# A change to a kernel

A Trainium2 kernel in raw Bass. Each change is traced through the code before it is run; then its result is given, and at the end why.

## The inputs

From the reference program:

~~~python
D_MODEL = 1024
BATCH = 1
SEQ = 128
DEPTH = 4
DEC_BATCH = 1
DEC_SEQ = 256
PAST_LEN = 128
GRID_W = 64
N_MIXERS = 4
N_LAYERS_POOL = (DEPTH + 3) // 4
N_LAYERS_SSD = (DEPTH + 2) // 4
N_LAYERS_CONV = (DEPTH + 1) // 4
N_LAYERS_ATTN = DEPTH // 4
N_MOD = 6
EPS = 1e-6
POOL_WINDOWS = (2, 4, 8, 16)
POOL_GROUP = D_MODEL // len(POOL_WINDOWS)
SSD_D_INNER = 2 * D_MODEL
SSD_HEAD_DIM = 64
SSD_HEADS = SSD_D_INNER // SSD_HEAD_DIM
SSD_GROUPS = 8
SSD_STATE = 128
SSD_CONV = 3
SSD_CHUNK = 128
SSD_GN = SSD_GROUPS * SSD_STATE
SSD_CONV_DIM = SSD_D_INNER + 2 * SSD_GN
SSD_IN_DIM = SSD_D_INNER + SSD_CONV_DIM + 2 * SSD_HEADS
CONF_KERNEL = 31
ATTN_HEADS = 8
ATTN_KV_HEADS = 2
ATTN_HEAD_DIM = 128
ROPE_THETA = 10000.0
Q_BLOCK = 128
FFN_DIM = 2816
FFN_CONV = 3
kernel_name = 'hybrid_diffusion_prefix_trunk_step'
~~~

The reference program's inputs, by name, type and shape:

~~~text
x_prompt: float32 [1, 128, 1024]
x_sample: float32 [1, 256, 1024]
state_ssd: float32 [1, 1, 2, 32, 64, 128]
cache_k: float32 [1, 1, 128, 2, 128]
cache_v: float32 [1, 1, 128, 2, 128]
c: float32 [1, 1024]
c_ctx: float32 [1024]
w_mod: float32 [4, 1024, 6144]
b_mod: float32 [4, 6144]
norm_g: float32 [4, 4, 1024]
pool_w: float32 [1, 4, 256, 256]
pool_scale: float32 [1, 1024]
ssd_w_in: float32 [1, 1024, 6208]
ssd_conv_w: float32 [1, 3, 4096]
ssd_conv_b: float32 [1, 4096]
ssd_dt_bias: float32 [1, 2, 32]
ssd_a_log: float32 [1, 2, 32]
ssd_d: float32 [1, 2, 32]
ssd_norm_g: float32 [1, 2048]
ssd_w_out: float32 [1, 2048, 1024]
conf_w_in: float32 [1, 1024, 2048]
conf_b_in: float32 [1, 2048]
conf_dw: float32 [1, 31, 1024]
conf_dw_b: float32 [1, 1024]
conf_ln_g: float32 [1, 1024]
conf_ln_b: float32 [1, 1024]
conf_w_out: float32 [1, 1024, 1024]
conf_b_out: float32 [1, 1024]
attn_w_qkv: float32 [1, 1024, 1536]
attn_q_g: float32 [1, 128]
attn_k_g: float32 [1, 128]
attn_w_o: float32 [1, 1024, 1024]
ffn_w_in: float32 [4, 1024, 5632]
ffn_dw: float32 [4, 3, 5632]
ffn_dw_b: float32 [4, 5632]
ffn_w_out: float32 [4, 2816, 1024]
~~~

## The kernel

This version passes the check below. Parts that the changes do not touch are left out, as marked.

~~~python
from contextlib import ExitStack
import numpy as np
import concourse.bass as bass
from concourse import mybir
F32 = mybir.dt.float32
F32R = mybir.dt.float32r
BF16 = mybir.dt.bfloat16
ALU = mybir.AluOpType
ACT = mybir.ActivationFunctionType
AX = mybir.AxisListType
P = 128
D = 1024
KD = D // P
CTX, LAT = 128, 256
LAT0 = CTX + 1
COLS = CTX + 1 + LAT + 1
AT = [0, LAT0, LAT0 + P]
# ... lines 18 to 25 left out
WINDOWS = (2, 4, 8, 16)
REACHED = P + max(WINDOWS) // 2
POOL_W = LAT0 + 2 * REACHED
POOL_LAT = [(LAT0, LAT0), (LAT0 + REACHED, COLS - REACHED)]
POOL_DEPTH = 4
# ... lines 31 to 39 left out
SCAN_SLOTS = SCAN_LAG + 1
C_SLOTS = 3
# ... lines 42 to 52 left out
QUARTER = 4
LANES = P // QUARTER
TAP_GROUPS = -(-TAPS31 // QUARTER)
# ... lines 56 to 62 left out
CONVOLVED_AT = [at - REACH for at in CGAP_AT]
LN_AT = [CONVOLVED_AT[0], CONVOLVED_AT[1], CONVOLVED_AT[1] + P]
LN_ORDER = [0, 1, *range(CONV_DVE, KD - 1), 2]
C_TAPS = CONV_DVE * TAPS31
C_BIN = C_TAPS + CONV_PE * QUARTER * TAP_GROUPS
C_DWB, C_LNG, C_LNB, C_ALL = (C_BIN + k * KD for k in (2, 3, 4, 5))
AH, AKV, AD = 8, 2, 128
REP = AH // AKV
PAST = 128
# ... lines 72 to 77 left out
SLOTS = 4
WIDE = 1024
# ... lines 80 to 82 left out
SHIFT0, SCALE0, GATE0, SHIFT1, SCALE1, GATE1 = range(6)
MOD_ORDER = [[SCALE0, SHIFT0, GATE0, SCALE1, SHIFT1, GATE1]] + [
    [SCALE0, SHIFT0, GATE0, SHIFT1, SCALE1, GATE1]] * (DEPTH - 1)
MOD_PIECES = 4
# ... lines 87 to 92 stand in the diff
MOD_SLOTS = 9
MOD_BYTES = 8 * D
MOD_BANK_COLS = 256
class Linear:
# ... lines 97 to 112 left out
        s.n0, s.conv0 = n, conv
# ... lines 114 to 121 left out
def mod_plan():
    total = 6 * DEPTH
    phases = [list(range(START_VECTORS))]
    while phases[-1][-1] + 1 < total:
        first = phases[-1][-1] + 1
        phases.append(list(range(first, min(first + END_VECTORS, total))))
    slot, uses, before, last, count = [], [], [], {}, {}
# ... lines 129 to 140 left out
def build_trunk(nc, a, out):
    lin, order, owner, dve_at = plan()
    phases, mod_slot, mod_uses, mod_before = mod_plan()
    chunks = len(owner)
    with ExitStack() as ctx:
        def sb(name, shape, dt=F32, stack=ctx):
            return stack.enter_context(nc.sbuf_tensor(name, shape, dt))
        def sem(name):
            return ctx.enter_context(nc.semaphore(name))
# ... lines 150 to 152 left out
        h_hi = sb("h_hi", [P, KD, COLS], F32R)
        with ExitStack() as part:
            under_h_lo = sb("under_h_lo", [P, KD, COLS], F32, part)
        h_lo = sb("h_lo", [P, KD, COLS], F32R)
# ... lines 157 to 166 left out
        w_hi = sb("w_hi", [P, SLOTS, WIDE], F32R)
        w_lo = sb("w_lo", [P, SLOTS, WIDE], F32R)
# ... lines 169 to 271 left out
        pool_sums = flat_wk[:, 0:len(WINDOWS) * COLS].rearrange("p (g n) -> p g n", g=len(WINDOWS))
        pooled_v = [flat_stage[:, k * 512:k * 512 + COLS] for k in range(POOL_DEPTH)]
# ... lines 274 to 282 left out
        state1 = [[under_h_lo[:, 2 * k + d, AT[1]:AT[1] + GW] for d in range(2)] for k in range(2)]
# ... lines 284 to 289 left out
        ln_inv = flat_stage[:, 512:515]
        pair = [ctx.enter_context(nc.psum_tensor(f"pair{i}", [P, 1024], F32)) for i in range(4)]
        def bank(i):
            return pair[i // 2][:, i % 2 * 512:(i % 2 + 1) * 512]
# ... lines 294 to 300 stand in the diff
            return h_rows[:, 0, :] if (t, c) == (0, 2) else wk[:, event(t, c) % 2, :]
# ... lines 302 to 308 stand in the diff
        cond_loaded = sem("cond_loaded")
        x_loaded = sem("x_loaded")
        vectors_loaded = sem("vectors_loaded")
        pool_loaded = sem("pool_loaded")
# ... lines 313 to 319 left out
        w_used = sem("w_used")
        mod_loaded = [sem(f"mod_loaded{i}") for i in range(MOD_SLOTS)]
        mod_used = sem("mod_used")
        mod_read = sem("mod_read")
        mod_done = sem("mod_done")
        coef_ready = sem("coef_ready")
# ... lines 326 to 331 left out
        sums_copied = sem("sums_copied")
        gate_spread = sem("gate_spread")
        gate_copied = sem("gate_copied")
        pooled_scaled = sem("pooled_scaled")
# ... lines 336 to 338 left out
        out_done = sem("out_done")
# ... lines 340 to 355 left out
        pooled_lo = sem("pooled_lo")
# ... lines 357 to 455 left out
        def stage_free(engine, e):
            if e >= 2:
                t, c = divmod(e - 2, 3)
                engine.wait_ge(h_lo_pool, lows_on_pool(t))
# ... lines 460 to 466 stand in the diff
        def tile_there(engine, m):
            if m >= CONV_DVE:
                engine.wait_ge(pe_conv, m - CONV_DVE + 1)
# ... lines 470 to 479 left out
        def wait_out(engine, t, c):
            if c < 2:
                engine.wait_ge(out_done, 2 * t + c + 1)
            else:
                engine.wait_ge(w_used, lin[OUT[t]].n0 + lin[OUT[t]].chunks)
# ... lines 485 to 500 left out
                    yield h, c, 3 * h + c
        def first_piece(n):
            return MOD_PIECES * phases[n][0]
# ... lines 504 to 511 stand in the diff
            if s < 2:
                return mod_raw[:, s, :]
            if n <= 1:
                return mod_more[:, s - 2, :]
            if n == 3:
                tile, at = mod_y[s - 2]
                return tile[:, at, :]
# ... lines 519 to 533 left out
        def _(sp):
            done = [0]
            def load_mod(p):
                if mod_before[p] is not None:
                    sp.wait_ge(mod_used, mod_before[p] + 1)
                i, j = divmod(p, MOD_PIECES)
                l = i // 6
                sp.dma_start(mod_tile(p), a["w_mod"][l, MOD_ORDER[l][i % 6], j]).then_inc(mod_loaded[mod_slot[p]], 16)
            def load_to(n):
                while done[0] < n:
                    m = done[0]
                    s = owner[m]
                    if m >= SLOTS:
                        sp.wait_ge(w_low_pool, m - SLOTS + 1)
                        sp.wait_ge(w_low_dve, dve_at[m - SLOTS])
                    sp.dma_start(raw[:, m % SLOTS, 0:s.width], a[s.name][m - s.n0]).then_inc(w_loaded[m % SLOTS], 16)
                    done[0] += 1
# ... lines 551 to 569 left out
            load_to(2)
            for p in range(2 * MOD_PIECES, 3 * MOD_PIECES):
                load_mod(p)
            sp.dma_start(rowc[:, :], a["pool_scale"].broadcast_to([P, D])).then_inc(pool_scale_loaded, 16)
            for p in range(3 * MOD_PIECES, MOD_PIECES * START_VECTORS):
                load_mod(p)
            load_to(4)
            load_ends(0, *range(MOD_PIECES))
            for to, name in ((taps, "taps"), (ssd_taps, "ssd_taps"), (dt_rows, "dt_rows"), (ssd_cols, "ssd_cols")):
                sp.dma_start(to[tuple(slice(None) for _ in to.shape)], a[name]).then_inc(tables_loaded, 16)
            load_to(lin["ffn_in0"].n0 + SLOTS)
            load_ends(0, MOD_PIECES, MOD_PIECES + 1)
            def scan_traffic():
                for g in range(GROUPS):
# ... lines 584 to 586 left out
                    else:
                        sp.wait_ge(h_lo_dve, lows_on_dve(1, 2))
                        sp.wait_ge(mod_used, end_pieces(1)[-1] + 1)
# ... lines 590 to 598 left out
            def g_read(i):
                return (MOD_BYTES * (i + 1) - 1) // (8 * COLS)
            for n, s in enumerate(order[1:], 1):
                if s.name.startswith("ffn_in"):
# ... lines 603 to 609 stand in the diff
                        load_ends(t, 0, 1)
                        load_to(s.n0 + 13)
                    load_gate(t)
                    load_to(s.n0 + s.chunks)
                    if t == 1:
                        load_ends(t, 0, 1)
                elif s.name.startswith("ffn_out"):
                    l = int(s.name[-1])
                    t = 2 * l + 1
                    for k in range(s.chunks):
                        load_to(s.n0 + k + 1)
                        if t < 7:
# ... lines 622 to 624 left out
                            for i in range(6):
                                if k == min(g_read(i) + 7, KF - 1):
                                    sp.wait_ge(w_used, s.n0 + g_read(i) + 1)
                                    load_ends(t, 2 + i)
                    if t < 7:
                        load_to(order[n + 1].n0 + SLOTS)
                        load_ends(t, *range(MOD_SLOTS, 12))
                elif s.name == "ssd_out":
                    load_to(s.n0 + SLOTS)
# ... lines 634 to 636 left out
                    load_to(s.n0 + 13)
                    sp.wait_ge(w_used, s.n0 + 6)
                    load_ends(2, 2, 7)
                    load_to(s.n0 + s.chunks)
                    sp.wait_ge(y_lo_ready, KI)
                    load_ends(2, 4, 5, 6)
                    sp.wait_ge(w_used, s.n0 + 11)
# ... lines 644 to 690 left out
        def _(pool):
            done = [0]
            def low_to(n):
                while done[0] < min(n, chunks):
                    m = done[0]
                    w = low_split(owner[m])
                    pool.wait_ge(w_rounded, m + 1)
                    pool.tensor_tensor(w_lo[:, m % SLOTS, 0:w], raw[:, m % SLOTS, 0:w],
                                       w_hi[:, m % SLOTS, 0:w].bitcast(F32), ALU.subtract).then_inc(w_low_pool, 1)
                    done[0] += 1
            def unit_low(t, c):
                e, cols = event(t, c), slice(AT[c], AT[c] + P)
# ... lines 703 to 757 left out
            def conf_pool():
                n0 = lin["conf_in"].n0
                wait_out(pool, 3, 2)
                pool.wait_ge(mod_used, end_pieces(3)[-1] + 1)
# ... lines 762 to 782 left out
            def rope_pool():
                n0 = lin["qk"].n0
                pool.wait_ge(attn_loaded, 32)
                for i, t in enumerate(QK_ORDER):
                    low_to(n0 + i + 5)
                    pool.wait_ge(qk_normed, i + 1)
                    to = q_turned[:, t, :] if t < AH else k_all[:, t - AH, PAST:]
# ... lines 790 to 812 left out
        def _(act):
            done = [0]
            def round_to(n):
                while done[0] < min(n, chunks):
                    m = done[0]
                    w = owner[m].width
                    act.wait_ge(w_loaded[m % SLOTS], 16 * (m // SLOTS + 1))
                    if m >= SLOTS:
                        act.wait_ge(w_used, m - SLOTS + 1)
                    act.activation(w_hi[:, m % SLOTS, 0:w], raw[:, m % SLOTS, 0:w], ACT.Copy).then_inc(w_rounded, 1)
                    done[0] += 1
# ... lines 824 to 827 left out
            def first(t, c):
                i = squares(t, c, 0)
                if t == 0:
                    act.wait_ge(pre_ready, c + 1)
                    act.activation(junk[:, :], sum_of(t, c), ACT.Square,
                                   accum_out=ssq[:, i:i + 1]).then_inc(ssq_ready, 1)
                elif t == 2:
                    act.wait_ge(ssd_inv_ready, 1)
                    wait_out(act, t, c)
                    act.activation(junk[:, :], pair[c][:, :], ACT.Square, scale=ssd_inv[:, c:c + 1],
                                   accum_out=ssq[:, i:i + 1]).then_inc(ssq_ready, 1)
                else:
                    wait_out(act, t, c)
                    act.activation(junk[:, :], pair[c][:, :], ACT.Square,
                                   accum_out=ssq[:, i:i + 1]).then_inc(ssq_ready, 1)
                root(i)
            def second(t, c):
                i = squares(t, c, 1)
                act.wait_ge(x_ready, event(t, c) + 1)
                act.activation(junk[:, :], x[:, c, :], ACT.Square, accum_out=ssq[:, i:i + 1]).then_inc(ssq_ready, 1)
                root(i)
            def unit_stage(t, c):
                e, s = event(t, c), STREAM[c]
                l, part = (t + 1) // 2, 2 * ((t + 1) % 2)
                turned_to = turned_pair(t, c)
                act.wait_ge(unit_turned, 2 * e + 1)
                act.wait_ge(coef_ready, 4 * l + part + 1)
                act.wait_ge(mod_done, vector_done(l, SHIFT1 if part else SHIFT0))
                stage_free(act, e)
                for k in range(4):
                    ins = act.activation(stage[:, e % 2, k, :], turned_to[:, k * P:(k + 1) * P], ACT.Identity,
                                         scale=coef[:, l % 2, part, s, k:k + 1],
                                         bias=modc[:, l % 2, SHIFT1 if part else SHIFT0, s, k:k + 1])
                ins.then_inc(stage_act, 1)
            def unit_high(t, c):
                e, cols = event(t, c), slice(AT[c], AT[c] + P)
                act.wait_ge(stage_act, e + 1)
                if c < 2:
                    act.wait_ge(stage_dve, e + 1)
                    act.activation(h_hi[:, :, cols], stage[:, e % 2, :, :], ACT.Copy).then_inc(h_hi_ready, 1)
                else:
                    for half in range(2):
                        ks = slice(4 * half, 4 * half + 4)
                        if half:
                            act.wait_ge(stage_dve, e + 1)
                        act.activation(h_hi[:, ks, cols], stage[:, e % 2, ks, :], ACT.Copy).then_inc(h_hi_ready, 1)
            def gate_copy(s):
                act.wait_ge(gate_spread, s + 1)
                act.activation(gb[:, s, :], pair[3][:, :], ACT.Copy).then_inc(gate_copied, 1)
# ... lines 877 to 889 stand in the diff
                unit_high(0, 1)
                unit_stage(0, 2)
                unit_high(0, 2)
                round_to(n + 4)
            def transition(t, n):
                first(t, 0)
                second(t, 0)
                first(t, 1)
                unit_stage(t, 0)
                second(t, 1)
                unit_high(t, 0)
                first(t, 2)
                unit_stage(t, 1)
                second(t, 2)
                unit_high(t, 1)
                round_to(n + 1)
                unit_stage(t, 2)
                unit_high(t, 2)
                round_to(n + 4)
# ... lines 909 to 916 left out
            def ffn_in(l):
                s = lin[f"ffn_in{l}"]
                p0 = l * PAIRS
                for j in range(FFN_TILES):
                    c, pr = s.conv0 + j, j // 2
                    if j % 2 == 0 and j:
                        act.wait_ge(gate_ready, p0 + pr)
                        act.activation(g_hi[:, pr - 1, :], gate[:, (pr - 1) % 2, :], ACT.Copy).then_inc(g_hi_ready, 1)
# ... lines 925 to 931 stand in the diff
                        act.wait_ge(conv_done, c)
                        act.activation(sil[:, pr % 2, :], acc[:, (j - 1) % 4, :], ACT.Silu).then_inc(sil_ready, 1)
                act.wait_ge(gate_ready, p0 + PAIRS)
                act.activation(g_hi[:, PAIRS - 1, :], gate[:, (PAIRS - 1) % 2, :], ACT.Copy).then_inc(g_hi_ready, 1)
            def ssd_conv():
                s = lin["ssd_conv"]
                for j in range(CONV_TILES):
                    act.wait_ge(w_used, s.n0 + j + 1)
# ... lines 940 to 943 left out
                    round_to(s.n0 + j + 5)
# ... lines 945 to 949 left out
            def z_evac(m):
                s = lin["ssd_z"]
                act.wait_ge(w_used, s.n0 + m + 1)
                act.activation(zt[:, m, :], z_bank(m)[:, 0:COLS], ACT.Silu).then_inc(evac, 1)
                round_to(s.n0 + m + 5)
            def dt_prepare():
                act.activation(rowc[:, 960:1024], dt_rows[:, 1, :], ACT.Exp).then_inc(dt_act, 1)
                act.wait_ge(w_used, lin["ssd_dt"].n0 + 1)
                act.activation(dt_columns, bank(7)[0:NDT, 0:COLS], ACT.Copy).then_inc(evac, 1)
                round_to(lin["ssd_dt"].n0 + 5)
# ... lines 960 to 974 left out
            def scan_act():
                for g, c, u, v in steps():
                    if c:
                        if v >= C_SLOTS:
                            act.wait_ge(s_y, latent_step(v - C_SLOTS) + 1)
                        for d in range(2):
                            act.wait_ge(s_cum, 2 * u + d + 1)
                            to, exponent = c_scaled[v % C_SLOTS], seg_bank(u, d)
                            if to is None:
                                to, exponent = c_split[:, 2 * d:2 * d + 2, :], exponent.rearrange("p (k n) -> p k n", k=2)
                            else:
                                to = to[:, d, :]
                            act.activation(to, exponent, ACT.Exp).then_inc(s_cexp, 1)
                    for d in range(2):
# ... lines 989 to 991 left out
                        to = decay[u % SCAN_SLOTS][:, d, :]
# ... lines 993 to 1011 left out
            def conf_mix():
# ... lines 1013 to 1026 left out
                for m in range(2 * KD):
# ... lines 1028 to 1030 left out
                    act.wait_ge(w_used, s.n0 + m + 1)
# ... lines 1032 to 1072 left out
            def qk_mix():
                s = lin["qk"]
                for i in range(QK + 1):
                    if i < QK:
                        t = QK_ORDER[i]
                        act.wait_ge(w_used, s.n0 + i + 1)
# ... lines 1079 to 1092 left out
                for c in range(3):
                    if c < 2:
                        act.wait_ge(v_done, c + 1)
                    else:
                        act.wait_ge(w_used, lin["v"].n0 + 2)
                    act.activation(v_rows[:, c, :], bank(c)[:, 0:AKV * AD], ACT.Copy).then_inc(v_copied, 1)
                round_to(lin["attn_out"].n0 + SLOTS)
            def attn_act():
                for u in range(3 * AH + 3):
# ... lines 1102 to 1117 left out
                    if u >= 3:
# ... lines 1119 to 1121 left out
                        act.activation(h_hi[:, h, AT[c]:AT[c] + P], bank(4 + b % 2)[:, 0:P], ACT.Copy).then_inc(att_hi, 1)
# ... lines 1123 to 1129 left out
                root(c)
            act.wait_ge(coef_ready, 1)
            for k in range(KD + 2):
                if k < KD:
# ... lines 1134 to 1141 stand in the diff
                    ins.then_inc(pooled_scaled, 1)
                if k >= 2:
                    act.wait_ge(pooled_shifted, k - 1)
                    act.activation(h_hi[:, k - 2, :], pooled_v[(k - 2) % POOL_DEPTH], ACT.Copy).then_inc(pooled_hi, 1)
            transition0(lin["ffn_in0"].n0)
            act.wait_ge(tables_loaded, 64)
            for l in range(DEPTH):
# ... lines 1149 to 1154 left out
                if l == 2:
                    conf_mix()
                    round_to(lin["conf_out"].n0 + KD)
                    transition(4, lin["ffn_in2"].n0)
                if l == 3:
                    qk_mix()
                    attn_act()
                    round_to(lin["attn_out"].n0 + KD)
# ... lines 1163 to 1166 left out
                round_to(lin[f"ffn_out{l}"].n0 + KF)
                if l + 1 < DEPTH:
                    transition(2 * l + 1, lin[["ssd_conv", "conf_in", "qk"][l]].n0)
                    if l == 1:
                        act.wait_ge(mod_used, end_pieces(3)[-1] + 1)
                        act.dma_start(conf_tab[:, :], a["conf_tab"]).then_inc(conf_loaded, 16)
                    if l == 2:
                        act.wait_ge(mod_used, end_pieces(5)[-1] + 1)
# ... lines 1175 to 1180 left out
        def _(vec):
# ... lines 1182 to 1184 left out
            def low_to(n):
                while done[0] < min(n, chunks):
                    m = done[0]
                    s = owner[m]
                    w0, w1 = low_split(s), s.width
                    if w0 < w1:
                        vec.wait_ge(w_rounded, m + 1)
                        vec.tensor_tensor(w_lo[:, m % SLOTS, w0:w1], raw[:, m % SLOTS, w0:w1],
                                          w_hi[:, m % SLOTS, w0:w1].bitcast(F32), ALU.subtract).then_inc(w_low_dve, 1)
                    done[0] += 1
            def mod_vector(i):
                l, v = i // 6, MOD_ORDER[i // 6][i % 6]
                vec.wait_ge(mod_used, MOD_PIECES * (i + 1))
                if i > START_VECTORS + END_VECTORS - 1 and (i - START_VECTORS) % END_VECTORS == 0 and i + 1 < 6 * DEPTH:
                    vec.wait_ge(mod_used, MOD_PIECES * (i + 2))
                vec.transpose(mod_turned[:, i % 2, :, :].rearrange("p t r -> p (t r)"),
                              mod_bank(i)).then_inc(mod_read, 1)
                vec.wait_ge(mod_read, i + 1)
                vec.tensor_tensor(modc[:, l % 2, v, :, :], mod_turned[:, i % 2, :, 0:2].rearrange("p t s -> p s t"),
                                  b_mod[:, l, v, :].unsqueeze(1).broadcast_to([P, 2, KD]), ALU.add).then_inc(mod_done, 1)
            def coefficient(l, part):
                v = [SCALE0, GATE0, SCALE1, GATE1][part]
                gain = gains[:, l, part, :].unsqueeze(1).broadcast_to([P, 2, KD])
                vec.wait_ge(mod_done, vector_done(l, v))
                if part % 2 == 0:
                    vec.scalar_tensor_tensor(out=coef[:, l % 2, part, :, :], in0=modc[:, l % 2, v, :, :], scalar=1.0,
                                             in1=gain, op0=ALU.add, op1=ALU.mult).then_inc(coef_ready, 1)
                else:
                    vec.tensor_tensor(coef[:, l % 2, part, :, :], modc[:, l % 2, v, :, :], gain, ALU.mult
                                      ).then_inc(coef_ready, 1)
# ... lines 1215 to 1229 left out
            def before_weigh(t, c):
                e = event(t, c)
                wait_out(vec, t, c)
                if e > 2 and last_unit(e - 2):
                    vec.wait_ge(unit_turned, 2 * (e - 2) + 2)
                vec.wait_ge(pool_scale_loaded, 16)
                vec.tensor_tensor(sum_of(t, c), pair[c][:, :], rowc[:, :], ALU.mult).then_inc(pre_ready, 1)
            def weigh(t, c):
                e, s = event(t, c), STREAM[c]
                to = sum_of(t, c)
                src = pair[c][:, :]
                if t == 0:
                    vec.wait_ge(pre_ready, c + 1)
                    src = to
                else:
                    wait_out(vec, t, c)
                    if e >= 2 and last_unit(e - 2):
                        vec.wait_ge(unit_turned, 2 * (e - 2) + 2)
                if t:
                    vec.wait_ge(gb_loaded, 16 * t)
                else:
                    vec.wait_ge(gate_copied, s + 1)
                vec.wait_ge(ssq_ready, squares(t, c, 0) + 1)
                vec.tensor_tensor(to, src, gb[:, s, :], ALU.mult).then_inc(weighed, 1)
            def residual(t, c):
                e, i = event(t, c), squares(t, c, 0)
                invert(i)
                if t == 2:
                    ch.did(vec.tensor_tensor(inv[:, i:i + 1], inv[:, i:i + 1], ssd_inv[:, c:c + 1], ALU.mult))
                    ch.wait()
                vec.wait_ge(weighed, e + 1)
                vec.scalar_tensor_tensor(out=x[:, c, :], in0=sum_of(t, c), scalar=inv[:, i:i + 1], in1=x[:, c, :],
                                         op0=ALU.mult, op1=ALU.add).then_inc(x_ready, 1)
            def unit(t, c):
                e, i = event(t, c), squares(t, c, 1)
                invert(i)
                vec.wait_ge(x_ready, e + 1)
                if e == 2:
                    vec.wait_ge(unit_turned, 2)
                vec.tensor_scalar(wk[:, e % 2, :], x[:, c, :], inv[:, i:i + 1], None, ALU.mult).then_inc(unit_ready, 1)
            def unit_stage(t, c):
                e, s = event(t, c), STREAM[c]
                l, part = (t + 1) // 2, 2 * ((t + 1) % 2)
                turned_to = turned_pair(t, c)
                vec.wait_ge(unit_turned, 2 * e + 2)
                vec.wait_ge(coef_ready, 4 * l + part + 1)
                vec.wait_ge(mod_done, vector_done(l, SHIFT1 if part else SHIFT0))
                stage_free(vec, e)
                for k in range(4, KD):
                    ins = vec.tensor_scalar(stage[:, e % 2, k, :], turned_to[:, k * P:(k + 1) * P],
                                            coef[:, l % 2, part, s, k:k + 1],
                                            modc[:, l % 2, SHIFT1 if part else SHIFT0, s, k:k + 1], ALU.mult, ALU.add)
                ins.then_inc(stage_dve, 1)
            def unit_low(t, c):
                e, cols = event(t, c), slice(AT[c], AT[c] + P)
                for half in range(2) if c == 2 else (1,):
                    ks = slice(0, KD) if c == 1 else slice(4 * half, 4 * half + 4)
                    vec.wait_ge(h_hi_ready, highs_made(t, c, half))
                    vec.tensor_tensor(h_lo[:, ks, cols], stage[:, e % 2, ks, :], h_hi[:, ks, cols].bitcast(F32),
                                      ALU.subtract).then_inc(h_lo_dve, 1)
            def transition0(n):
# ... lines 1291 to 1320 stand in the diff
                unit(t, 0)
                weigh(t, 1)
                residual(t, 1)
                unit_stage(t, 0)
                unit(t, 1)
                weigh(t, 2)
                residual(t, 2)
                unit_stage(t, 1)
                unit_low(t, 0)
                unit(t, 2)
                unit_low(t, 1)
                unit_stage(t, 2)
                low_to(n + 1)
                unit_low(t, 2)
                low_to(n + 4)
                end_vectors(t)
            def ffn_in(l):
                s = lin[f"ffn_in{l}"]
                p0 = l * PAIRS
                for j in range(FFN_TILES):
# ... lines 1341 to 1346 left out
                        vec.wait_ge(g_hi_ready, p0 + pr)
                        vec.tensor_tensor(g_lo[:, pr - 1, :], gate[:, (pr - 1) % 2, :], g_hi[:, pr - 1, :].bitcast(F32),
                                          ALU.subtract).then_inc(g_lo_ready, 1)
                    vec.wait_ge(tap_first, c + 1)
# ... lines 1351 to 1356 stand in the diff
                        mod_vector(phases[1][2])
                        coefficient(1, 0)
                    if j % 2:
# ... lines 1360 to 1366 left out
            def ssd_conv():
                s = lin["ssd_conv"]
                for j in range(CONV_TILES):
# ... lines 1370 to 1377 left out
                    low_to(s.n0 + j + 5)
                low_to(lin["ssd_z"].n0 + 4)
            def dt_prepare():
# ... lines 1381 to 1436 left out
                for h in range(HPG):
                    for to, rows in ((cum_ctx[:, h, :], cum_rows[:, 0, :]), (cum_lat[:, :, h, :], cum_rows[:, 1:3, :])):
                        vec.tensor_scalar(to, rows.bitcast(F32), head_col[:, h:h + 1], None, ALU.mult).then_inc(s_selected, 1)
# ... lines 1440 to 1512 left out
            def conf_mix():
# ... lines 1514 to 1519 left out
                for k in range(CONV_PE):
                    at = C_TAPS + k * QUARTER * TAP_GROUPS
# ... lines 1522 to 1564 left out
            def qk_mix():
                n0 = lin["qk"].n0
                vec.wait_ge(attn_loaded, 32)
                def rotate(i):
# ... lines 1569 to 1574 left out
                    to = q_turned[:, t, :] if t < AH else k_all[:, t - AH, PAST:]
                    vec.wait_ge(qk_cos, i + 1)
                    vec.wait_ge(qk_sin, i + 1)
                    vec.tensor_tensor(to, to, rot_sin[:, i % 2, :], ALU.add).then_inc(qk_turned, 1)
# ... lines 1579 to 1592 left out
            def attn_dve():
                def o_low(b):
                    h, c = b // 3, b % 3
                    vec.wait_ge(att_hi, b + 1)
                    cols = slice(AT[c], AT[c] + P)
# ... lines 1598 to 1625 left out
            vec.memset(h_hi[:, :, CTX:LAT0].bitcast(F32), 0.0)
            vec.memset(h_hi[:, :, COLS - 1:COLS].bitcast(F32), 0.0)
            vec.memset(h_lo[:, :, CTX:LAT0].bitcast(F32), 0.0)
            vec.memset(h_lo[:, :, COLS - 1:COLS].bitcast(F32), 0.0).then_inc(vec_init, 1)
# ... lines 1630 to 1635 left out
            mod_vector(0)
            coefficient(0, 0)
            vec.wait_ge(sums_made, 1)
            for g in range(len(WINDOWS)):
                vec.tensor_copy(pool_sums[:, g, :], bank((0, 1, 2, 4)[g])[:, 0:COLS]).then_inc(sums_copied, 1)
            mod_vector(1)
# ... lines 1642 to 1649 stand in the diff
                    for s, cols in enumerate((slice(0, LAT0), slice(LAT0, COLS))):
                        ins = vec.scalar_tensor_tensor(out=v[:, cols], in0=pool_sums[:, k // 2, cols],
                                                       scalar=modc[:, 0, SHIFT0, s, k:k + 1], in1=v[:, cols],
                                                       op0=ALU.mult, op1=ALU.add)
# ... lines 1654 to 1657 left out
                if k >= 2:
                    vec.wait_ge(pooled_hi, k - 1)
                    vec.tensor_tensor(h_lo[:, k - 2, :], pooled_v[(k - 2) % POOL_DEPTH], h_hi[:, k - 2, :].bitcast(F32),
                                      ALU.subtract).then_inc(pooled_lo, 1)
            transition0(lin["ffn_in0"].n0)
            vec.wait_ge(tables_loaded, 64)
            for l in range(DEPTH):
# ... lines 1665 to 1670 left out
                if l == 2:
                    conf_mix()
                    low_to(lin["conf_out"].n0 + KD)
                    transition(4, lin["ffn_in2"].n0)
                if l == 3:
                    qk_mix()
                    attn_dve()
                    low_to(lin["attn_out"].n0 + KD)
                    transition(6, lin["ffn_in3"].n0)
                ffn_in(l)
                low_to(lin[f"ffn_out{l}"].n0 + KF)
                if l + 1 < DEPTH:
                    transition(2 * l + 1, lin[["ssd_conv", "conf_in", "qk"][l]].n0)
                else:
                    for c in range(3):
                        weigh(7, c)
                        residual(7, c)
        @block.tensor
        def _(ten):
            def chunk_ready(n):
                ten.wait_ge(w_low_pool, n + 1)
                ten.wait_ge(w_low_dve, dve_at[n])
# ... lines 1693 to 1700 stand in the diff
                to = mod_bank(i)
                for k in range(2):
                    for q in range(4):
                        ins = ten.matmul(to[32 * q:32 * q + 32, :], cond32[:, 2 * j + k, :], w[:, k, :, q, :],
                                         start=j == 0 and k == 0, stop=j == MOD_PIECES - 1 and k == 1,
                                         skip_group_check=True)
                ins.then_inc(mod_used, 1)
# ... lines 1708 to 1711 left out
            def turn_gate(t):
                l, part = t // 2, 1 + 2 * (t % 2)
                ten.wait_ge(coef_ready, 4 * l + part + 1)
# ... lines 1715 to 1725 left out
            def tile(to, n, w, cols, behind=None):
                for k in range(KD):
                    if behind is not None and k == 4:
                        ten.wait_ge(h_lo_dve, lows_on_dve(behind, 2, 1))
                    wh, wl = (v[:, n % SLOTS, k * w:(k + 1) * w] for v in (w_hi, w_lo))
                    ten.matmul(to, wh, h_hi[:, k, cols], start=k == 0, stop=False, skip_group_check=True)
                    ten.matmul(to, wh, h_lo[:, k, cols], start=False, stop=False, skip_group_check=True)
                    ins = ten.matmul(to, wl, h_hi[:, k, cols], start=False, stop=k == KD - 1, skip_group_check=True)
                return ins
            def fill(t, first, last):
                ten.wait_ge(weighed, event(t, 0) + 1)
                for p in end_pieces(t)[first:last]:
                    mod_piece(p)
# ... lines 1739 to 1741 left out
            def in_tile(s, j, t):
                if t == 0 and j == 2:
                    ten.wait_ge(mod_read, START_VECTORS)
                elif t and j in (2, 3):
# ... lines 1746 to 1754 stand in the diff
                for half in range(2):
                    to = bank(2 * c + half)
                    wh, wl = (v[:, n % SLOTS, half * 512:(half + 1) * 512] for v in (w_hi, w_lo))
                    ten.matmul(to, hi[:, k, cols], wh, start=first, stop=False)
                    ten.matmul(to, lo[:, k, cols], wh, start=False, stop=False)
                    ins = ten.matmul(to, hi[:, k, cols], wl, start=False, stop=last)
                return ins
            def out_product(s, t, hi, lo, ready, free, started=False):
                count = s.chunks
                for k in range(count - TAIL):
                    chunk_ready(s.n0 + k)
# ... lines 1766 to 1770 left out
                    ins.then_inc(w_used, 1)
                for c in range(3):
                    for k in range(count - TAIL, count):
                        if c == 0:
                            chunk_ready(s.n0 + k)
                            ready(k)
                        ins = out_part(hi, lo, k, s.n0 + k, c, False, k == count - 1)
                        if c == 2:
                            ins.then_inc(w_used, 1)
                            if k == count - TAIL and t < 7:
                                turn_unit(t, 0)
                    if c < 2:
                        ins.then_inc(out_done, 1)
                if t < 7:
                    fills = FILLS[len(end_pieces(t))]
                    fill(t, 0, fills[0])
# ... lines 1787 to 1799 left out
            def ffn_out(l):
                s = lin[f"ffn_in{l}"]
                def free(c):
                    if l == 0 and c == 2:
                        ten.wait_ge(mod_read, START_VECTORS + END_VECTORS)
# ... lines 1805 to 1809 left out
            def z_tiles(first, last):
                z = lin["ssd_z"]
                for m in range(first, last):
# ... lines 1813 to 1817 left out
                    tile(z_bank(m)[:, 0:COLS], z.n0 + m, P, slice(0, COLS)).then_inc(w_used, 1)
            def dt_prepare():
                dt = lin["ssd_dt"]
                chunk_ready(dt.n0)
                tile(bank(7)[0:NDT, 0:COLS], dt.n0, NDT, slice(0, COLS)).then_inc(w_used, 1)
# ... lines 1823 to 1834 left out
                ten.matmul(bank(5)[:, 192:384], ones[:, :], adt.rearrange("p c h -> p (c h)"),
                           start=True, stop=True, skip_group_check=True).then_inc(dt_pe, 1)
# ... lines 1837 to 1845 left out
            def scan_pe():
# ... lines 1847 to 1872 left out
                def outside_of(u, d):
                    ten.matmul(seg_bank(u, d), ident_r[:, :], outside[:, d, :].unsqueeze(1).broadcast_to([P, HPG, P]),
                               start=False, stop=True, skip_group_check=True).then_inc(s_seg, 1)
# ... lines 1876 to 1886 left out
                for g, c, u, v in steps():
# ... lines 1888 to 1892 left out
                    cols = slice(c0, c0 + P)
# ... lines 1894 to 1900 left out
                    for d in range(2):
# ... lines 1902 to 1905 left out
                        ten.matmul(seg_bank(u, d), group_row[:, col:col + 1].broadcast_to([P, P]),
                                   (cum_lat[:, c - 1, :, :] if c else cum_ctx[:, :, :]).rearrange("p h i -> p (h i)"),
                                   start=True, stop=False,
                                   skip_group_check=True).then_inc(s_cum, 1)
# ... lines 1910 to 1996 left out
            def attn():
# ... lines 1998 to 2025 left out
                for c in range(3):
                    cols = slice(AT[c], AT[c] + P)
                    for k in range(KD):
                        n = v.n0 + k // 4
                        wh, wl = (z[:, n % SLOTS, k % 4 * AKV * AD:(k % 4 + 1) * AKV * AD] for z in (w_hi, w_lo))
# ... lines 2031 to 2033 left out
                        if c == 2 and k % 4 == 3:
                            ins.then_inc(w_used, 1)
# ... lines 2036 to 2094 left out
                out_product(lin["attn_out"], 6, h_hi, h_lo, ready, free)
            def pool_mix():
                for p in range(MOD_PIECES):
                    mod_piece(p)
                ten.wait_ge(pool_loaded, 16)
                def over_rows(to, rows, g):
                    ten.matmul(to[:, 0:LAT0], rows(0), pool_m[:, g, 0:LAT0], start=True, stop=True, skip_group_check=True)
                    for c in (1, 2):
                        at, col = POOL_LAT[c - 1]
                        ins = ten.matmul(to[:, col:col + REACHED], rows(c), pool_m[:, g, at:at + REACHED],
                                         start=c == 1, stop=c == 2, skip_group_check=True)
                    return ins
                def spread_gate(s):
                    for k in range(KD):
                        ins = ten.matmul(pair[3][:, k * P:(k + 1) * P], coef[:, 0, 1, s, k:k + 1].broadcast_to([P, P]),
                                         ident[:, :], start=True, stop=True, skip_group_check=True)
                    ins.then_inc(gate_spread, 1)
                for g in range(len(WINDOWS)):
                    ins = over_rows(bank((0, 1, 2, 4)[g]), lambda c: ones[:, :], g)
# ... lines 2114 to 2170 stand in the diff
            for l in range(DEPTH):
                if l == 1:
                    ssd()
                if l == 2:
# ... lines 2175 to 2188 left out
def pool_matrices():
    m = np.zeros((P, len(WINDOWS), POOL_W), np.float32)
    for g, win in enumerate(WINDOWS):
        for n in (CTX, LAT):
# ... lines 2193 to 2199 left out
            else:
                for i, (at, col) in enumerate(POOL_LAT):
                    m[:, g, at:at + REACHED] = f[i * P:(i + 1) * P, col - LAT0:col - LAT0 + REACHED]
# ... lines 2203 to 2276 left out
~~~

## The check

Each version is built for the chip and then run in the instruction-level simulator with its race detector on. The run must end, and the outputs must be finite and agree with the reference within bounds. A version can fail by a data race, a semaphore race, a deadlock, NaN or inf, wrong values, a read of memory that it has not written, or a refusal by the build. The simulator fills memory that was never written with NaN and refuses most reads of bytes that still belong to an earlier tile.

## Change 1, to the kernel above

~~~diff
--- before.py
+++ after.py
@@ -87,6 +87,8 @@
 START_VECTORS = 5
 START_SLOTS = 9
 SHIFT0_BEHIND = 3
+GATE1_BEFORE = 2
+GATE1_TURNED_BEHIND = 5
 END_VECTORS = 3
 INSIDE_SLOTS = 2
 INSIDE_FIRST = 2
@@ -294,7 +296,7 @@
         ROW_BANK = bank(4)
         def mod_bank(i):
             if i < START_VECTORS + END_VECTORS:
-                return bank((5, 3, 5, 0, 1, 7, 5, 6)[i])[:, 0:MOD_BANK_COLS]
+                return bank((5, 5, 5, 0, 1, 7, 5, 6)[i])[:, 0:MOD_BANK_COLS]
             r = (i - START_VECTORS) % END_VECTORS
             return bank(r // 2)[:, r % 2 * MOD_BANK_COLS:(r % 2 + 1) * MOD_BANK_COLS]
         def sum_of(t, c):
@@ -302,7 +304,7 @@
         def turned_pair(t, c):
             return pair[(3, 1, 2)[c] if t == 0 else 3]
         def pooled_bank(k):
-            return bank((6, 7, 0, 1)[k % POOL_DEPTH])
+            return bank((6, 7, 1, 3)[k % POOL_DEPTH])
         def tile_bank(j):
             return bank((j + 2) % 4)
         consts = sem("consts")
@@ -460,7 +462,7 @@
                 engine.wait_ge(h_lo_dve, lows_on_dve(t, c))
         def squares(t, c, which):
             if t == 0:
-                return 3 + ((0, 2), (1, 3), (4, 5))[c][which]
+                return 3 + ((0, 2), (1, 4), (3, 5))[c][which]
             return 3 + (2 * event(t, c) + which if t < 2 * DEPTH - 1 else 2 * event(t, 0) + c)
         def tap_bank(m):
             return bank((7, 6)[m % 2])[:, 0:CONVOLVED]
@@ -504,8 +506,10 @@
         def end_pieces(t):
             return range(first_piece(t + 1), first_piece(t + 1) + MOD_PIECES * len(phases[t + 1])) if t < 7 else range(0)
         def inside_piece(l, j):
-            i = j - INSIDE_FIRST + MOD_PIECES
-            return end_pieces(0)[i] if l == 0 and MOD_PIECES <= i < len(end_pieces(0)) else None
+            i = j - INSIDE_FIRST + GATE1_BEFORE
+            return end_pieces(0)[i] if l == 0 and GATE1_BEFORE <= i < len(end_pieces(0)) else None
+        def gate_turned_behind(t):
+            return 3 if t else GATE1_TURNED_BEHIND
         def mod_tile(p):
             n = max(m for m in range(len(phases)) if first_piece(m) <= p)
             s = mod_slot[p]
@@ -603,7 +607,7 @@
                     t = 2 * int(s.name[-1]) + 1
                     if t == 1:
                         for i in range(INSIDE_SLOTS, len(end_pieces(0)) - MOD_PIECES):
-                            load_to(s.n0 + INSIDE_FIRST + i + 2)
+                            load_to(s.n0 + INSIDE_FIRST + MOD_PIECES - GATE1_BEFORE + i + 2)
                             load_ends(0, MOD_PIECES + i)
                     else:
                         load_to(s.n0 + 7)
@@ -877,13 +881,13 @@
             def transition0(n):
                 gate_copy(0)
                 first(0, 0)
+                first(0, 1)
                 gate_copy(1)
-                first(0, 1)
                 second(0, 0)
+                first(0, 2)
                 second(0, 1)
-                first(0, 2)
+                second(0, 2)
                 round_to(n + 2)
-                second(0, 2)
                 unit_stage(0, 0)
                 unit_high(0, 0)
                 unit_stage(0, 1)
@@ -925,7 +929,7 @@
                     act.wait_ge(w_used, s.n0 + j + 1)
                     act.activation(acc[:, j % 4, :], tile_bank(j)[:, 0:COLS], ACT.Identity, scale=taps[:, l, j, 1:2],
                                    bias=taps[:, l, j, 3:4]).then_inc(acc_ready, 1)
-                    if j == 3:
+                    if j == gate_turned_behind(l):
                         copy_row(2 * l)
                     round_to(s.n0 + j + 5)
                     if j % 2:
@@ -1134,8 +1138,8 @@
                     act.wait_ge(pooled, k + 1)
                     if k >= POOL_DEPTH:
                         act.wait_ge(pooled_lo, k - POOL_DEPTH + 1)
-                    if k == POOL_DEPTH:
-                        round_to(2)
+                    if k in (POOL_DEPTH, POOL_DEPTH + 2):
+                        round_to(k // 2 - 1)
                     for s, cols in enumerate((slice(0, LAT0), slice(LAT0, COLS))):
                         ins = act.activation(pooled_v[k % POOL_DEPTH][:, cols], pooled_bank(k)[:, cols], ACT.Identity,
                                              scale=coef[:, 0, 0, s, k:k + 1])
@@ -1291,30 +1295,28 @@
                 mod_vector(2)
                 coefficient(0, 1)
                 before_weigh(0, 0)
+                before_weigh(0, 1)
                 weigh(0, 0)
-                before_weigh(0, 1)
                 residual(0, 0)
+                before_weigh(0, 2)
                 weigh(0, 1)
                 residual(0, 1)
                 unit(0, 0)
-                before_weigh(0, 2)
+                weigh(0, 2)
+                residual(0, 2)
                 unit(0, 1)
                 mod_vector(3)
                 coefficient(0, 2)
-                weigh(0, 2)
-                residual(0, 2)
+                unit(0, 2)
                 mod_vector(4)
-                unit(0, 2)
                 unit_stage(0, 0)
                 unit_stage(0, 1)
                 unit_low(0, 0)
+                unit_stage(0, 2)
                 unit_low(0, 1)
-                unit_stage(0, 2)
                 low_to(n + 1)
                 unit_low(0, 2)
                 low_to(n + 4)
-                mod_vector(phases[1][0])
-                coefficient(0, 3)
             def transition(t, n):
                 weigh(t, 0)
                 residual(t, 0)
@@ -1351,6 +1353,9 @@
                     vec.scalar_tensor_tensor(out=acc[:, j % 4, 0:COLS - 1], in0=b[:, 1:COLS], scalar=taps[:, l, j, 2:3],
                                              in1=acc[:, j % 4, 0:COLS - 1], op0=ALU.mult, op1=ALU.add).then_inc(conv_done, 1)
                     low_to(s.n0 + j + 5)
+                    if l == 0 and j == 3:
+                        mod_vector(phases[1][0])
+                        coefficient(0, 3)
                     if l == 0 and j == 7:
                         mod_vector(phases[1][1])
                     if l == 0 and j == 11:
@@ -1642,8 +1647,8 @@
             vec.wait_ge(mod_done, 2)
             vec.wait_ge(sums_copied, len(WINDOWS))
             for k in range(KD + 2):
-                if k == KD:
-                    low_to(2)
+                if k > POOL_DEPTH and k % 2:
+                    low_to(k // 2 - 1)
                 if k < KD:
                     vec.wait_ge(pooled_scaled, k + 1)
                     v = pooled_v[k % POOL_DEPTH]
@@ -1693,8 +1698,8 @@
             def mod_piece(p):
                 i, j = divmod(p, MOD_PIECES)
                 ten.wait_ge(mod_loaded[mod_slot[p]], 16 * mod_uses[p])
-                if j == 0 and i == 2:
-                    ten.wait_ge(mod_read, 1)
+                if j == 0 and i in (1, 2):
+                    ten.wait_ge(mod_read, i)
                 if j == 0 and i in (3, 4):
                     ten.wait_ge(pre_ready, 1)
                 w = mod_tile(p).rearrange("p (k t q c) -> p k t q c", k=2, q=4, c=32)
@@ -1746,9 +1751,9 @@
                     ten.wait_ge(mod_read, phases[t + 1][min(j - 1, len(phases[t + 1]) - 1)] + 1)
                 chunk_ready(s.n0 + j)
                 tile(tile_bank(j)[:, 0:COLS], s.n0 + j, P, slice(0, COLS), t if j == 0 else None).then_inc(w_used, 1)
-                if j == 3:
+                if j == gate_turned_behind(t):
                     turn_gate(t + 1)
-                if j == 4:
+                if j == gate_turned_behind(t) + 1:
                     ten.wait_ge(row_copied, t + 1)
             def out_part(hi, lo, k, n, c, first, last):
                 cols = slice(AT[c], AT[c] + P)
@@ -2114,57 +2119,61 @@
                 ins.then_inc(sums_made, 1)
                 ten.wait_ge(rows_ready, 3)
                 for k in range(KD):
-                    if k in (2, 3):
-                        ten.wait_ge(sums_copied, k - 1)
+                    if k == 2:
+                        ten.wait_ge(sums_copied, 2)
                     if k >= POOL_DEPTH:
                         ten.wait_ge(pooled_scaled, k - POOL_DEPTH + 1)
                     over_rows(pooled_bank(k), lambda c: h_rows[:, c, k * P:(k + 1) * P], k // 2).then_inc(pooled, 1)
                     if k == SHIFT0_BEHIND:
                         for p in range(MOD_PIECES, 2 * MOD_PIECES):
                             mod_piece(p)
-                for p in range(2 * MOD_PIECES, 3 * MOD_PIECES):
-                    mod_piece(p)
-                chunk_ready(0)
-                chunk_ready(1)
-                ten.wait_ge(pooled_lo, KD)
-                for c in range(3):
-                    cols = slice(AT[c], AT[c] + P)
-                    if c == 1:
-                        ten.wait_ge(mod_read, 2)
-                    if c == 2:
-                        ten.wait_ge(mod_read, 3)
-                        ten.wait_ge(sums_copied, len(WINDOWS))
-                    for g in range(4):
-                        to = pair[c][:, g * 256:(g + 1) * 256]
-                        for kk in range(2):
-                            k, at = 2 * g + kk, (2 * (g % 2) + kk) * 256
-                            wh, wl = (v[:, g // 2, at:at + 256] for v in (w_hi, w_lo))
-                            ten.matmul(to, h_hi[:, k, cols], wh, start=kk == 0, stop=False, skip_group_check=True)
-                            ten.matmul(to, h_lo[:, k, cols], wh, start=False, stop=False, skip_group_check=True)
-                            ins = ten.matmul(to, h_hi[:, k, cols], wl, start=False, stop=kk == 1, skip_group_check=True)
-                        if c == 2 and g % 2:
-                            ins.then_inc(w_used, 1)
-                    if c < 2:
-                        ins.then_inc(out_done, 1)
-                        if c == 0:
-                            ten.wait_ge(coef_ready, 2)
-                            ten.wait_ge(pooled_scaled, KD)
-                        else:
-                            ten.wait_ge(gate_copied, 1)
-                        spread_gate(c)
-                for p in range(3 * MOD_PIECES, 4 * MOD_PIECES - 1):
+                def product(g, c):
+                    chunk_ready(g // 2)
+                    ten.wait_ge(pooled_lo, 2 * g + 2)
+                    cols, to = slice(AT[c], AT[c] + P), pair[c][:, g * 256:(g + 1) * 256]
+                    for kk in range(2):
+                        k, at = 2 * g + kk, (2 * (g % 2) + kk) * 256
+                        wh, wl = (v[:, g // 2, at:at + 256] for v in (w_hi, w_lo))
+                        ten.matmul(to, h_hi[:, k, cols], wh, start=kk == 0, stop=False, skip_group_check=True)
+                        ten.matmul(to, h_lo[:, k, cols], wh, start=False, stop=False, skip_group_check=True)
+                        ins = ten.matmul(to, h_hi[:, k, cols], wl, start=False, stop=kk == 1, skip_group_check=True)
+                    return ins
+                v2 = 2 * MOD_PIECES
+                ten.wait_ge(sums_copied, len(WINDOWS))
+                for g in range(2):
+                    mod_piece(v2 + g)
+                    for c in range(3):
+                        ins = product(g, c)
+                ins.then_inc(w_used, 1)
+                mod_piece(v2 + 2)
+                ten.wait_ge(pooled_scaled, KD)
+                for c in range(2):
+                    product(2, c)
+                mod_piece(v2 + 3)
+                for c in range(2):
+                    product(3, c).then_inc(out_done, 1)
+                ten.wait_ge(coef_ready, 2)
+                spread_gate(0)
+                ten.wait_ge(mod_read, 3)
+                product(2, 2)
+                product(3, 2).then_inc(w_used, 1)
+                ten.wait_ge(gate_copied, 1)
+                spread_gate(1)
+                for p in range(3 * MOD_PIECES, 4 * MOD_PIECES):
                     mod_piece(p)
                 ten.wait_ge(gate_copied, 2)
                 turn_unit(0, 0)
-                for p in range(4 * MOD_PIECES - 1, START_VECTORS * MOD_PIECES):
-                    mod_piece(p)
                 ten.wait_ge(pre_ready, 2)
                 turn_unit(0, 1)
+                for p in range(4 * MOD_PIECES, 4 * MOD_PIECES + 2):
+                    mod_piece(p)
                 ten.wait_ge(pre_ready, 3)
                 turn_unit(0, 2)
+                for p in range(4 * MOD_PIECES + 2, START_VECTORS * MOD_PIECES):
+                    mod_piece(p)
                 ten.wait_ge(stage_act, 1)
                 ten.wait_ge(stage_dve, 1)
-                fill(0, 0, MOD_PIECES)
+                fill(0, 0, GATE1_BEFORE)
             ten.wait_ge(cond_ready, 1)
             ten.wait_ge(consts, CONSTS)
             pool_mix()
~~~

### Trace

1. Hunks in order.
 - Constants GATE1_BEFORE=2 and GATE1_TURNED_BEHIND=5 are new.
 - `mod_bank`: vector 1 moves from bank 3 to bank 5.
 - `pooled_bank` becomes (6,7,1,3).
 - `squares` is renumbered for t=0.
 - `inside_piece` and `gate_turned_behind`: pieces run inside ffn_in0, and the turn of the gate moves.
 - SP: `load_to` targets in ffn_in0 rise by 2.
 - ACT: `transition0` order; `copy_row` position; `round_to` in the pooling loop.
 - DVE: `transition0` order; vector 5 and `coefficient(0, 3)` move to j=3; `low_to` in the pooling loop.
 - PE: `mod_piece` waits, `in_tile`, and the products of `pool_mix`.

2. Does vector 1 in bank 5 collide with vectors 0 and 2? `if j == 0 and i in (1, 2): ten.wait_ge(mod_read, i)`. Piece 4 waits for transpose 0 and piece 8 for transpose 1. DVE runs `mod_vector(1)` before its pooling loop, needing only mod_used 8, which PE reaches after k=3. Pieces 4 to 7 need mod_read 1, which follows pieces 0 to 3. No cycle is formed.

3. Pooled banks. The sums lie in banks 0, 1, 2, 4. k=2 writes bank 1 after `sums_copied` 2, the copy of bank 1. k=3 writes bank 3, which vector 1 no longer uses. k=4 to 7 return to 6, 7, 1, 3 behind pooled_scaled 1 to 4. Each reuse is covered.

4. Products. `pair[c][:, g * 256:...]`: g=0,1 fall in banks 0, 2, 4 and g=2,3 in banks 1, 3, 5. The first six follow sums_copied 4. Banks 1 and 3 follow `ten.wait_ge(pooled_scaled, KD)`. Bank 5 holds vector 2, and `product(2, 2)` follows mod_read 3. Vector 2's pieces interleave with products in other banks, so no open group loses its bits. The Trainium skill's PSUM page says that `first_mm` clears bits, not data, over the bank; group g is finished before g+1 opens in the same bank, so its sum survives.

5. Operands. `ten.wait_ge(pooled_lo, 2 * g + 2)` covers h_lo rows 2g and 2g+1; DVE made each after pooled_hi, so h_hi is covered too. `chunk_ready(g // 2)` covers the weights. w_used rises after (1,2) and (3,2), the last uses of slots 0 and 1. out_done rises for c=0 then c=1, matching `2 * t + c + 1`; c=2 waits for w_used 2. The counts agree.

6. The gate. `spread_gate(0)` writes banks 6 and 7 after all pooled reads; `spread_gate(1)` waits gate_copied 1; `turn_unit(0, 0)` waits gate_copied 2. Vectors 3 and 4 go into banks 0 and 1 after pre_ready 1, the only read of the products in pair[0]. `turn_unit(0, 1)` and `(0, 2)` wait pre_ready 2 and 3 for pairs 1 and 2.

7. ACT's squares run first0=0, first1=1, second0=2, first2=3, second1=4, second2=5. The table `((0, 2), (1, 4), (3, 5))` is the same. DVE reaches `before_weigh(0, 2)` after residual(0,0), which needs only square 0 and gate_copied 1, so first(0,2) is fed. Unit(0,2) waits unit_turned 2 from turn_unit(0,0); mod_vector(3) needs pieces 12 to 15, before that turn; mod_vector(4) needs piece 19, after the turn of unit 2, and DVE issues unit(0,2) first. The cross-waits resolve.

8. ffn_in0. fill gives pieces 20 and 21 in bank 7 after stage_act and stage_dve 1, the reads of pair[3]. `inside_piece` gives end piece j for j=2..11: vector 5 ends at j=3, vector 6 at j=7, vector 7 at j=11. DVE takes them at exactly those j. `turn_gate(1)` at j=5 needs coef_ready 4, made by DVE at j=3. ACT's `copy_row(0)` also moves to 5 and PE waits for it at j=6. SP's loop runs i=2..7 with load_to(n0+8..n0+13) and end pieces 6..11: end piece 6 follows piece 4, now used at j=4, with chunks through n0+7 already loaded. That shift matches.

9. End pieces 2 and 3 are now read at j=2 and 3 instead of before ffn_in0. Could their tiles be overwritten there? Their slots and the memory behind `mod_more` are in left-out lines, so this stays undecided.

10. Rounding. ACT: `if k in (POOL_DEPTH, POOL_DEPTH + 2)`: k=4 gives round_to(1), k=6 gives round_to(2). DVE: `if k > POOL_DEPTH and k % 2: low_to(k // 2 - 1)`: k=5 gives 1, k=7 gives 2, k=9 gives 3. The first two follow their rounds. At k=9 chunk 2 belongs to ffn_in0. If `w0 < w1`, DVE waits w_rounded 3, which ACT gives only in `round_to(n + 2)` with n=2, after second(0,2). ACT would stand at gate_copy(0), PE at pooled_lo 8, and pooled_lo 8 comes later in this very k=9 trip: a closed cycle. If `low_split` gives Pool the whole of an ffn_in chunk, the body only steps `done` and nothing waits. `low_split` is left out; the guard `if w0 < w1` shows that some linears have no DVE share.

11. Is an ffn_in share on DVE shown? `low_to(n + 1)` and `low_to(s.n0 + j + 5)` reach ffn_in chunks, but without a DVE share the body only steps `done`, so they do not decide. DVE already carries the taps and gates there, which makes a Pool-only split plausible.

12. Forecast: PSUM reuse, semaphore counts and cross-engine order all close. The risk is low_to(3) at k=9, a certain hang if chunk 2 has a DVE share and harmless by `if w0 < w1` otherwise. The storage of end pieces 2 and 3 is a smaller open point. No printed line completes a failure, so a pass is slightly favoured, with deadlock as the leading alternative. The riskiest new access among those that close is `product(2, 2)` into bank 5, closed by `ten.wait_ge(mod_read, 3)`.

Verdict before the run: it passes the check (chance of passing: 57 in 100).

### Result

The version deadlocked.

~~~text
DeadlockException: Deadlock detected!
simulate(): machine quiescent with 46 timeline(s) still parked — deadlock:
  core 0 I-10009: parked on SemWait { wait: SyncWait { sync_type: semaphore, id: 160, ant_name: Some("pooled_lo"), wait_mode: sem_ge_imm, wait_value: Some(8), wait_reg: None }, receive_overhead_ns: 29 }
  core 0 I-1510: parked on SemWait { wait: SyncWait { sync_type: semaphore, id: 154, ant_name: Some("h_hi_ready"), wait_mode: sem_ge_imm, wait_value: Some(1), wait_reg: None }, receive_overhead_ns: 35 }
[cut]
~~~

## Trying a fix

Step 10 found it: `pooled_lo` 8 is the wait of `product(3, 0)`, and `low_to(3)` at k=9 likely parks DVE before that increment. The other printed wait, `h_hi_ready` 1, lies downstream; the message is cut. The pooling loop must stop at chunks 0 and 1.

~~~diff
--- before.py
+++ after.py
@@ -1648,5 +1648,5 @@
             vec.wait_ge(sums_copied, len(WINDOWS))
             for k in range(KD + 2):
-                if k > POOL_DEPTH and k % 2:
+                if POOL_DEPTH < k < KD and k % 2:
                     low_to(k // 2 - 1)
                 if k < KD:
~~~

DVE now calls `low_to(1)` at k=5 and `low_to(2)` at k=7, both behind rounds ACT can give, and k=9 goes straight to the eighth `pooled_lo`. Chunk 2 is taken by `low_to(n + 1)` in `transition0`, after its round. No count changes. What remains is a fault the hang hid: the storage of end pieces 2 and 3, now read inside ffn_in0, rests on left-out lines. Chance of passing: 83 in 100.

The patched version passed the check.

The pass confirms the cause. The one edited line removes only the k=9 call, which would change nothing if chunk 2 had no DVE share; the try had to guess that share from the left-out `low_split`. The patch cures the fault and gives up only that early call, keeping the calls at k=5 and k=7. The patched version was not run on a chip, and no run tested the change's other hunks alone.

## Why change 1 failed

The rule comes from the code: a queue in order cannot pass a wait whose increment depends on its own later instruction. The kernel before the change had `if k == KD:` with `low_to(2)`, which stopped at chunk 1, the last chunk that ACT rounds before `transition0`. A chip would hang too (not run): the Trainium skill's page on debugging hangs lists an unsatisfiable set of semaphore waits as a cause.

The trace in hindsight. Step 10 drew the whole cycle. Step 11 went wrong: it weighed a Pool-only split as plausible because DVE "already carries the taps and gates there", and it gave the calls no weight, though it was right that they do not decide. `low_split` is indeed not printed, but the printed calls lean one way. `transition0` is called only with ffn_in0's n0 and sets `low_to(n + 1)` between `unit_low(0, 1)` and `unit_low(0, 2)`, and DVE's `ffn_in` calls `low_to(s.n0 + j + 5)` for every tile. Such placing serves little if those chunks give DVE nothing.

The mismatch with ACT, whose `round_to` stops at 2 in the pooling loop, says nothing of the share, but it marked the k=9 call as the one out of step. Step 10 also read too much into `if w0 < w1`: the guard allows a linear with no DVE share but does not show that one exists. Step 12 said that the cross-engine order closes, which the cycle of step 10 contradicts wherever chunk 2 has a DVE share. It should have ranked the deadlock first.

Step 9's open point on end pieces 2 and 3, which the try called a fault that the hang hid, is untouched by the patch. The patched version passed, so the check found no fault there.

To carry over. When a call is spread over loop trips by a condition on the trip number, list every trip that meets it, the tail trips included. Compare the count asked in each with what the producing engine can issue before it reaches a wait that depends, directly or through another engine, on a later instruction of the asking queue.
